# A change to a kernel

A Trainium2 kernel in raw Bass. Each change is traced through the code before it is run; then its result is given, and at the end why.

## The inputs

From the reference program:

~~~python
D_MODEL = 1024
BATCH = 1
SEQ = 256
DEPTH = 1
N_ATTN_HEADS = 8
HEAD_DIM = 64
D_ATTN = N_ATTN_HEADS * HEAD_DIM
MOBA_BLOCK = 256
MOBA_TOPK = 3
Q_CHUNK = 16
N_BUCKETS = 32
MAX_EXACT = N_BUCKETS // 2
MAX_DISTANCE = 128
D_LRU = D_MODEL // 2
N_LRU_BLOCKS = 8
LRU_BLOCK = D_LRU // N_LRU_BLOCKS
LRU_CONV_W = 4
LRU_C = 8.0
D_MIX = D_ATTN + D_LRU
D_IN_PROJ = 3 * D_ATTN + 2 * D_LRU
D_FF = 2816
FFN_CONV_W = 3
RMS_EPS = 1e-6
DEPTH_2 = 2
GRID_W = 64
NA_HEADS = 16
NA_HEAD_DIM = D_MODEL // NA_HEADS
NA_WIN_H = 8
NA_WIN_W = 16
MLA_HEADS = 16
MLA_Q_LORA = D_MODEL // 4
MLA_KV_LORA = D_MODEL // 8
MLA_NOPE = 64
MLA_ROPE = 32
MLA_V = 64
ROPE_THETA = 10000.0
Q_BLOCK = 128
FFN_DIM = 2816
N_EXPERTS = 8
TOP_K = 2
EXPERT_DIM = 1792
NORM_EPS = 1e-6
_drawn_inputs = setup_inputs
def setup_inputs(seed=0):
    out = dict(first_inputs(seed))
    for name, value in second_inputs(seed + 1).items():
        if name != "x":
            out[name + "_2"] = value
    return out
def setup_inputs(seed=0):
    import zlib
    import numpy as np
    out = dict(_drawn_inputs(seed))
    spreads = {}
    factors = {'b_r': 8.0,
     'b_i': 8.0,
     'b_conv_ffn': 3.061,
     'b_ada_2': 3.505,
     'na_rpb_2': 8.0,
     'mla_q_norm_2': 8.0,
     'mla_w_uq_2': 3.033,
     'mla_kv_norm_2': 8.0,
     'final_norm_2': 5.568}
    for name, (base, spread) in spreads.items():
        noise = np.random.default_rng([zlib.crc32(name.encode()), seed]).standard_normal(out[name].shape)
        drawn = base * np.exp(spread * noise) if base else spread * noise
        out[name] = __import__('jax').numpy.asarray(drawn.astype(out[name].dtype))
    for name, factor in factors.items():
        out[name] = (out[name] * factor).astype(out[name].dtype)
    return out
~~~

## The kernel

This version passes the check below. Parts that the changes do not touch are left out, as marked.

~~~python
import math
from contextlib import ExitStack
import numpy as np
import concourse.bass as bass
from concourse import mybir
F32 = mybir.dt.float32
F32R = mybir.dt.float32r
I32 = mybir.dt.int32
ALU = mybir.AluOpType
ACT = mybir.ActivationFunctionType
AXX = mybir.AxisListType.X
P = 128
S = 256
NT = S // P
D = 1024
KT = D // P
EPS = 1e-6
HD = 64
H1 = 8
DA = H1 * HD
DL = D // 2
LT = DL // P
NBK = 32
CW = 4
FF = 2816
FT = FF // P
GU_STEPS = FT // 2
DN_CHUNKS = FT // 2
H2 = 16
GW = 64
GR = S // GW
RPB_H, RPB_W = 15, 31
# ... lines 33 to 35 left out
NE = 8
# ... lines 37 to 42 left out
CHUNK = 2048
NRAW, NSPLIT, NADA = 4, 2, 2
MOE_RAW, MOE_SPLIT = NRAW + NADA, NSPLIT + 1
NHM = 4
N_PASS = 15
W_IN = 0
W_OUT = W_IN + 10
W_UP = W_OUT + 4
W_DOWN = W_UP + 2 * GU_STEPS
W_QKV = W_DOWN + DN_CHUNKS
W_NAO = W_QKV + 12
W_GU = W_NAO + 4
W_DN2 = W_GU + 2 * GU_STEPS
W_MDN = W_DN2 + DN_CHUNKS
W_UQ = W_MDN + 2
W_UKV = W_UQ + 2
W_MLO = W_UKV + 1
# ... lines 60 to 69 stand in the diff
        [("c", 8), ("g_pre_mix", 8), ("g_pre_ffn", 8), ("w_conv_lru", 16), ("b_conv_lru", 4), ("b_r", 4),
         ("b_i", 4), ("lam", 4), ("q_norm", 2), ("kv_norm", 1), ("b_conv_ffn", 44)],
        [("b_ada", 96)],
# ... lines 73 to 75 left out
    at = 0
# ... lines 77 to 86 left out
C_ID, C_IOTA, C_TRI, C_ONE = 0, 128, 256, 384
# ... lines 88 to 94 left out
def shape_constants():
# ... lines 96 to 101 left out
    col, key = (GW - 1 - i % GW)[:, None], np.arange(GW)[None, :]
    first = np.clip(col - 8, 0, GW - 16)
# ... lines 104 to 108 left out
    for at, f in ((C_COS, np.cos), (C_SIN, np.sin)):
# ... lines 110 to 125 left out
TURN_BANK = {s: 4 if s in (1, 3) else 0 for s in STAGES}
# ... lines 127 to 130 left out
class ExpertChunk:
    def __init__(self, base, reg=None, per=0):
        assert per % MOE_RAW == 0 and per % MOE_SPLIT == 0
        self.n = base if reg is None else base + reg * per
        at, part = base % MOE_RAW, base % MOE_SPLIT
# ... lines 136 to 143 left out
class Chain:
    def __init__(self, eng, sem):
        self.eng, self.sem, self.n = eng, sem, 0
    def count(self):
        return self.n
    def mark(self, ins):
        ins.then_inc(self.sem, 1)
        self.n += 1
        return self.count()
    def after(self, mark):
        self.eng.wait_ge(self.sem, mark)
    def link(self, ins):
        self.after(self.mark(ins))
def blocks(nc, a, out):
    ctx = ExitStack()
    with ctx:
        base = [(nc.sbuf_base + 63) // 64 * 64]
        def at(name, cols, dt=F32, offset=None, parts=P):
            if offset is None:
                offset = base[0]
                base[0] += (cols * 4 + 31) // 32 * 32
                assert base[0] <= nc.sbuf_usable_end, (name, base[0], nc.sbuf_usable_end)
            t = nc.alloc_sbuf_tensor_at(name, [parts, cols], dt, offset=offset)
            return t.ap() if hasattr(t, "ap") and callable(t.ap) else t[:, :]
        def room(cols):
            o = base[0]
            base[0] += cols * 4
            assert base[0] <= nc.sbuf_usable_end, base[0]
            return o
        sems = {}
        def sem(name):
            if name not in sems:
                sems[name] = ctx.enter_context(nc.semaphore(name))
            return sems[name]
# ... lines 178 to 180 left out
        ada_at = room(NADA * CHUNK)
        ada = at("ada", NADA * CHUNK, offset=ada_at).rearrange("p (s n) -> p s n", s=NADA)
        x = at("x", NT * D).rearrange("p (t n) -> p t n", t=NT)
        xn_at = room(NT * D)
        xn = at("xn", NT * D, offset=xn_at).rearrange("p (t n) -> p t n", t=NT)
        ahi_flat, alo_flat = at("ahi", KT * S, F32R), at("alo", KT * S, F32R)
        ahi, alo = (f.rearrange("p (k s) -> p k s", k=KT) for f in (ahi_flat, alo_flat))
# ... lines 188 to 194 stand in the diff
        vecs = at("vecs", VEC_COLS)
        cst = at("cst", C_ALL)
        small = at("small", 256)
        mod = at("mod", 4 * KT)
        hm = at("hm", NHM * S).rearrange("p (r s) -> p r s", r=NHM)
        union = base[0]
        here = [union]
        def u(name, cols, dt=F32, parts=P):
            o = here[0]
            here[0] += (cols * 4 + 31) // 32 * 32
            assert here[0] <= nc.sbuf_usable_end, (name, here[0], nc.sbuf_usable_end)
# ... lines 206 to 212 stand in the diff
            sbf = u(f"scores{tag}", 2 * 512).rearrange("p (r n) -> p r n", r=2)
            pbf = u(f"probs{tag}", 3 * 512).rearrange("p (r n) -> p r n", r=3)
            ptb = u(f"probsT{tag}", 2 * 512).rearrange("p (r n) -> p r n", r=2)
            return sbf, pbf, ptb
        here[0] = union
        core1 = core_buffers("1")
        qT1 = u("qT1", LT * S).rearrange("p (k s) -> p k s", k=LT)
        kT1 = u("kT1", LT * S).rearrange("p (k s) -> p k s", k=LT)
# ... lines 221 to 233 stand in the diff
        kT2 = u("kT2", KT * S).rearrange("p (k s) -> p k s", k=KT)
        v2 = u("v2", NT * D).rearrange("p (t n) -> p t n", t=NT)
        HB = H2 // 2
        bias2 = [u("bias2a", HB * 512), at("bias2b", HB * 512, offset=ada_at)]
        bias2 = [b.rearrange("p (h t n) -> p h t n", h=HB, t=NT) for b in bias2]
        here[0] = union
# ... lines 240 to 246 left out
        here[0] = union
# ... lines 248 to 271 left out
        core = {1: core1, 2: core2, 3: core3}
        ps = ctx.enter_context(nc.psum_tensor("ps", [P, 8, 512], F32))
        ident = cst[:, C_ID:C_ID + P]
        ones = cst[:, C_ONE:C_ONE + P]
# ... lines 276 to 288 left out
        def vec(name):
            _, _, n, col = VEC[name]
            return vecs[:, col:col + n]
        scratch = nc.dram_tensor("rel_table", [H1, 512], F32).ap()
# ... lines 293 to 345 left out
        hi_done, lo_done, mm_done = sem("hi_done"), sem("lo_done"), sem("mm_done")
        moe_hi, moe_lo, moe_mm = sem("moe_hi"), sem("moe_lo"), sem("moe_mm")
        ada_used = sem("ada_used")
        def attention_plan(n):
            causal = n == 1
            seg = [(0, 0, P), (1, P, S)] if causal else [(0, 0, S), (1, S, S)]
# ... lines 352 to 356 left out
        def _(sp):
            def load(c):
# ... lines 359 to 362 left out
                sp.dma_start(view(raws[ck.slot], k, n), dram_chunk(c)).then_inc(raw_in[ck.slot], 16)
            def load_expert(c, src, reg=None, per=0):
                ck = ExpertChunk(c, reg, per)
                if ck.first_use and ck.slot >= NRAW:
                    sp.wait_ge(sem("roped"), 1)
                elif ck.first_use:
                    sp.wait_ge(lo_done, 2 * (W_MOE + c - NRAW + 1))
                else:
                    sp.wait_ge(moe_lo, ck.n + 1)
                    if reg is not None:
                        sp.sem_inc(sem("sync_step"), 1)
                k, n = expert_shape(c)
                sp.dma_start(view(raws[ck.slot], k, n), src).then_inc(moe_in[ck.slot], 16)
            def load_ada(layer, j):
                g = layer * ADA_CHUNKS + j
                sp.wait_ge(ada_used, g + 1)
                part, k = j // KT, j % KT
# ... lines 380 to 397 stand in the diff
                return gu + c
            sp.dma_start(x, a["x"][0].rearrange("(t p) n -> p t n", p=P)).then_inc(sem("x_in"), 16)
            sp.dma_start(cst, a["consts"]).then_inc(sem("cst_in"), 16)
# ... lines 401 to 406 stand in the diff
                    rp = a["na_rpb_2"]
                    first = (hb * HB * RPB_H + i + 7 - r) * RPB_W + 15 - (GW - 1)
                    src = bass.AP(rp.tensor, rp.offset + first, [[1, GW], [RPB_H * RPB_W, HB], [1, GW]])
                    dst = bias2[hb][GW * (r % 2):GW * (r % 2) + GW, :, r // 2, i * GW:(i + 1) * GW]
                    sp.dma_start(dst, src).then_inc(sem(f"bias2_in{hb}"), 16)
            for c in range(at_, W_GU):
                load(c)
# ... lines 414 to 420 stand in the diff
            for c in range(at_, W_MOE):
                load(c)
            gu = a["moe_w_gu_2"][0].rearrange("e (k p) n -> p e k n", p=P)
            dn = a["moe_w_down_2"][0].rearrange("e (k p) n -> p e k n", p=P)
            def expert_chunk(c, e):
                if c < 16:
                    j, part, half = c // 4, c % 4 // 2, c % 2
# ... lines 428 to 433 left out
            sp.wait_ge(sem("experts_known"), 1)
            sp.wait_ge(lo_done, 2 * W_MOE)
            sp.wait_ge(sem("roped"), 1)
# ... lines 437 to 452 left out
        def _(pe):
# ... lines 454 to 497 left out
            def output_projection(first, k_all, bhi, blo, s, gated=None, after=None):
                def outs(t):
                    return [(n * 512, 512, ps[:, 4 + 2 * t + n, :]) for n in range(2)]
                for c in range(k_all // 2 - 1):
                    if gated:
                        pe.wait_ge(gated, c + 1)
                    for q in range(2):
                        begin(first + c, q)
                        k = 2 * c + q
                        for t in range(NT):
                            m = rows_block(first + c, q, 2, D, k, k == 0, False, bhi, blo, t, outs(t))
                        done(m)
                    if after:
                        after(c)
                c = k_all // 2 - 1
                if gated:
                    pe.wait_ge(gated, c + 1)
                begin(first + c, 1)
                for t in range(NT):
                    for q in range(2):
                        m = rows_block(first + c, q, 2, D, 2 * c + q, False, q == 1, bhi, blo, t, outs(t))
                    if t == 0:
                        m.then_inc(sem("tile_done"), 1)
                m.then_inc(mm_done, 2)
                if after:
                    after(c)
            def gate_up(gu, stage):
                for j in range(GU_STEPS):
                    pe.wait_ge(sem(f"gu_free{stage}"), j + 1)
# ... lines 527 to 563 stand in the diff
                        if i >= 2:
                            pe.wait_ge(sem("a_exp" if before else "a_sfree"), HEADS0[n] + i - 1)
                        if before:
# ... lines 567 to 617 left out
            def lru_gates(c):
                if c == 2:
                    pe.wait_ge(sem("rel_read"), 1)
                if c == 4:
                    pe.wait_ge(sem("wri_in"), 1)
                    pe.wait_ge(sem("xc_ready"), LT)
# ... lines 624 to 631 left out
            def head(ap):
                return lambda h: ap[HD * (h % 2):HD * (h % 2) + HD, h // 2, :]
# ... lines 634 to 660 stand in the diff
            rows_form(W_UKV, 1, 2048, ahi[:, 2:3], alo[:, 2:3], lambda t: [(n * 512, 512, ps[:, 4 * t + n, :]) for n in range(4)])
            pe.wait_ge(sem("ktok_ready"), 1)
# ... lines 663 to 787 left out
        def _(act):
            def split(c):
                ck = Chunk(c)
                act.wait_ge(raw_in[ck.slot], 16 * ck.loads)
                same = c < NSPLIT or chunk_shape(c) == chunk_shape(c - NSPLIT)
                for q in range(2):
                    if c >= NSPLIT:
                        act.wait_ge(mm_done, 2 * (c - NSPLIT) + (q + 1 if same else 2))
                    act.activation(part_of(whi[ck.half], c, q), part_of(raws[ck.slot], c, q), ACT.Copy).then_inc(hi_done, 1)
# ... lines 797 to 891 left out
            def attention(n, scale, side=None):
                heads, causal, seg = attention_plan(n)
                biased = n != 3
                for i in range(-1 if side else 0, heads + 5):
                    if side and 0 <= i + 1 < heads:
                        side(i + 1)
                    if 0 <= i < heads:
                        act.wait_ge(sem("a_max"), HEADS0[n] + i + 1)
                        if i >= 3:
                            act.wait_ge(sem("a_turned"), HEADS0[n] + i - 2)
                        for s, (qt, col, w) in enumerate(seg):
                            src = core[n][0][:, i % 2, col:col + w] if biased else ps[:, i % 2, col:col + w]
                            m = act.activation(core[n][1][:, i % 3, col:col + w], src, ACT.Exp,
                                               scale=1.0 if biased else scale,
                                               bias=(mx if biased else nmx)[:, i, qt:qt + 1],
                                               accum_out=sume[:, i, qt:qt + 1])
                        m.then_inc(sem("a_exp"), 1)
                    h = i - 2
                    if 0 <= h < heads:
                        act.wait_ge(sem("a_turned"), HEADS0[n] + h + 1)
                        if h >= 2:
                            act.wait_ge(sem("a_pv"), HEADS0[n] + h - 1)
                        w = 384 if causal else 512
                        o, src = core[n][2][:, h % 2, 0:w], ps[:, 2 + h % 2, 0:w]
                        if biased:
                            run = P if causal else GW
                            o, src = o.rearrange("p (b n) -> p b n", n=run), reversed_in(src, run)
                        act.activation(o, src, ACT.Copy)\
                            .then_inc(sem("a_pT"), 1)
                    h = i - 4
                    if 0 <= h < heads and h % 2 == 1:
                        j = h // 2
                        act.wait_ge(sem("a_pv"), HEADS0[n] + h + 1)
                        act.activation(ahi[:, j], ps[:, 4 + j % 2, 0:S], ACT.Copy).then_inc(sem("a_ohi"), 1)
# ... lines 926 to 928 left out
            def gate_biases(layer):
                for g in range(2):
                    src = a["b_ada_2"][layer:layer + 1, (2 + 3 * g) * D:(3 + 3 * g) * D].broadcast_to([P, D])
                    act.dma_start(gate_row[layer][g], src).then_inc(sem("gbias_in"), 16)
            def down(first, chunks):
                for c in range(chunks - 1):
                    split(first + c + 2)
            for k in range(LT):
                act.wait_ge(sem("lru_v"), k + 1)
                act.activation(lru[4][:, k], lru[4][:, k], ACT.Sqrt).then_inc(sem("lru_sqrt"), 1)
            attention(1, 1.0)
            for k in range(LT):
                act.wait_ge(sem("lru_out"), k + 1)
                act.activation(ahi[:, LT + k], lru[0][:, k], ACT.Copy).then_inc(sem("lru_hi"), 1)
# ... lines 943 to 946 left out
            act.dma_start(gvec, a["g_post_ffn"][0:1, :].broadcast_to([P, D])).then_inc(sem("gvec_in"), 16)
            turned(1)
            gate_biases(0)
            def ffn_conv(j, s):
                taps, b = vec("w_conv_ffn2"), vec("b_conv_ffn")
                for h in range(2):
                    for f in range(2):
# ... lines 954 to 974 stand in the diff
            split(W_QKV + 1)
            turned(2)
            for c in range(12):
                split(W_QKV + c + 2)
                act.wait_ge(mm_done, 2 * (W_QKV + c + 1))
# ... lines 980 to 988 left out
                act.activation(o, i, ACT.Copy).then_inc(sem("qkv2_free"), 1)
            attention(2, 1.0)
            down(W_NAO, 4)
            norm(3)
# ... lines 993 to 999 stand in the diff
            turned(4)
            split(W_UQ)
            split(W_UQ + 1)
            act.wait_ge(mm_done, 2 * W_UQ)
            act.wait_ge(sem("aT_ready"), TURN0[4] + KT)
            act.wait_ge(sem("mla_down"), 1)
# ... lines 1006 to 1010 left out
            act.activation(stm[:, 0:2], ssm[:, 0:2], ACT.Sqrt, scale=1.0 / QL, bias=epsc).then_inc(sem("stdm"), 1)
            act.activation(stm[:, 2:4], ssm[:, 2:4], ACT.Sqrt, scale=1.0 / KVL, bias=epsc).then_inc(sem("stdm"), 1)
# ... lines 1013 to 1090 left out
        def _(ve):
            own = Chain(ve, sem("ve_own"))
            def split(c):
                ck = Chunk(c)
                for q in range(2):
                    ve.wait_ge(hi_done, 2 * c + q + 1)
                    ve.tensor_tensor(part_of(wlo[ck.half], c, q), part_of(raws[ck.slot], c, q),
                                     part_of(whi[ck.half], c, q).bitcast(F32), ALU.subtract).then_inc(lo_done, 1)
# ... lines 1099 to 1110 left out
            def turned(s, scale, shift=None, tiles=KT, between=None):
                for k in range(tiles):
# ... lines 1113 to 1115 left out
                    src = ps[:, TURN_BANK[s] + k // 2, k % 2 * S:(k % 2 + 1) * S]
# ... lines 1117 to 1120 left out
                    m.then_inc(sem("modulated"), 1)
                    if between is not None and k == 3:
                        between()
# ... lines 1124 to 1130 stand in the diff
                    m = ve.tensor_scalar(o, ada[:, g % NADA], ck, None, ALU.mult)
                else:
                    ve.wait_ge(ada_used, g + NADA)
                    m = ve.scalar_tensor_tensor(o, ada[:, g % NADA], ck, o, ALU.mult, ALU.add)
                m.then_inc(ada_used, 1)
            ve.memset(epsc, EPS).then_inc(sem("eps_set"), 1)
            ve.sem_inc(ada_used, NADA)
            ve.sem_inc(moe_lo, MOE_RAW)
            ve.sem_inc(sem("pr_ready1"), 1)
            ve.sem_inc(sem("pr_ready3"), 1)
            ve.sem_inc(sem("gu_free1"), 2)
            ve.sem_inc(sem("gu_free3"), 2)
            z1 = own.mark(ve.memset(wr, 0.0))
            own.after(z1)
            ve.memset(wi, 0.0).then_inc(sem("wri_zero"), 1)
# ... lines 1146 to 1175 left out
            for c in range(10):
                split(c + 2)
                if c < 2:
                    for f in range(2):
                        k = 2 * c + f
                        ve.wait_ge(sem("tap3"), 2 * c + 2)
                        src = ps[:, 4 + c, f * S:(f + 1) * S]
# ... lines 1183 to 1187 left out
                                own.link(m)
                        m.then_inc(sem("xc_ready"), 1)
                    ve.wait_ge(sem("xc_ready"), 2 * c + 2)
# ... lines 1191 to 1196 stand in the diff
                ve.wait_ge(sem("exp_a"), k + 1)
# ... lines 1198 to 1208 stand in the diff
                        sc = ps[:, i % 2, 0:w_all]
                        if bias:
                            if i >= 2:
                                ve.wait_ge(sem("a_exp"), HEADS0[n] + i - 1)
                            src = core[n][0][:, i % 2, 0:w_all]
                            if n == 2:
                                ve.wait_ge(sem("bias2_masked"), 1 + i // HB)
# ... lines 1216 to 1218 left out
                        else:
                            src = sc
# ... lines 1221 to 1234 left out
                    if 0 <= h < heads and h % 2 == 1:
                        j = h // 2
                        ve.wait_ge(sem("a_ohi"), HEADS0[n] // 2 + j + 1)
                        ve.tensor_tensor(alo[:, j], ps[:, 4 + j % 2, 0:S], ahi[:, j].bitcast(F32), ALU.subtract)\
                            .then_inc(sem("a_out"), 1)
# ... lines 1240 to 1245 stand in the diff
                ve.tensor_tensor(lru[0][:, k], lru[5][:, k], lru[1][:, k], ALU.mult).then_inc(sem("lru_out"), 1)
            ve.wait_ge(sem("bias1_in"), 32)
            attention(1, HD ** -0.5, lambda i: bias1[:, i, :], lru_late)
            for k in range(LT):
                ve.wait_ge(sem("lru_hi"), k + 1)
                own.mark(ve.tensor_tensor(alo[:, LT + k], lru[0][:, k], ahi[:, LT + k].bitcast(F32), ALU.subtract))
# ... lines 1252 to 1259 stand in the diff
                    ve.wait_ge(sem("std"), NT * RMS0[f"r{s}"] + t + 1)
                    own.link(ve.reciprocal(rstd[:, t:t + 1], std[:, t:t + 1]))
                    o = ps[:, 4 + 2 * t:6 + 2 * t, :].rearrange("p b n -> p (b n)")
                    own.link(ve.scalar_tensor_tensor(xn[:, t], o, rstd[:, t:t + 1], gvec, ALU.mult, ALU.mult))
                    ve.tensor_tensor(x[:, t], x[:, t], xn[:, t], ALU.add).then_inc(sem("x_ready"), 1)
            def residual_gate(s, first):
                gate = gate_row[(s - 2) // 2][(s - 2) % 2]
                for t in range(NT):
                    if t == 0:
                        ve.wait_ge(sem("tile_done"), s + 1)
                    else:
                        ve.wait_ge(mm_done, 2 * first)
# ... lines 1272 to 1364 stand in the diff
            split(W_UQ + 1)
            ve.wait_ge(mm_done, 2 * W_UQ)
# ... lines 1367 to 1370 left out
            m.then_inc(sem("mla_down"), 1)
            ve.wait_ge(sem("mla_down"), 1)
# ... lines 1373 to 1376 left out
            for t in range(NT):
                own.mark(ve.tensor_scalar(xn[:, t, 0:QL], xn[:, t, 0:QL], rsm[:, t:t + 1], None, ALU.mult))
                ve.tensor_scalar(xn[:, t, QL:QL + KVL], xn[:, t, QL:QL + KVL], rsm[:, 2 + t:3 + t], None, ALU.mult)\
# ... lines 1380 to 1385 stand in the diff
            shape = [P, NT, NH3, 16]
            qr = qtok[:, :, :, HD:QKW].rearrange("p t h (i two) -> p t h i two", two=2)
            trig = [cst[:, at_:at_ + 32].rearrange("p (t o i) -> p t o i", t=NT, o=1).broadcast_to(shape)
# ... lines 1389 to 1397 left out
            ve.sem_inc(sem("roped"), 1)
# ... lines 1399 to 1564 left out
        def _(po):
            def turned(s, tiles=KT):
                for k in range(tiles):
                    po.wait_ge(sem("aT_hi"), TURN0[s] + k + 1)
                    po.tensor_tensor(alo[:, k], hm[:, k % NHM], ahi[:, k].bitcast(F32), ALU.subtract)\
                        .then_inc(sem("aT_ready"), 1)
            def attention(n):
                heads, causal, seg = attention_plan(n)
                for h in range(heads):
                    po.wait_ge(sem("a_rsum"), HEADS0[n] + h + 1)
                    for qt, col, w in seg:
# ... lines 1576 to 1603 stand in the diff
                mask = cst[:, C_NAM:C_NAM + GW].rearrange("p (o j) -> p o j", o=1).broadcast_to([P, HB * NT * GR, GW])
                v = bias2[hb].rearrange("p h t (i j) -> p (h t i) j", j=GW)
# ... lines 1606 to 1612 stand in the diff
            po.wait_ge(sem("mix_ready3"), 1)
            po.dma_start(rtr.rearrange("p (k e) -> p k e", k=KT), a["moe_w_router_2"][0].rearrange("(k p) e -> p k e", p=P))\
                .then_inc(sem("router_dma"), 16)
            po.dma_start(final_scale, a["final_norm_2"].rearrange("(o n) -> o n", o=1).broadcast_to([P, D])).then_inc(sem("final_in"), 16)
            po.wait_ge(sem("router_dma"), 16)
            po.sem_inc(sem("router_in"), 1)
            turned(5)
            def gathered_lo(count):
                po.wait_ge(sem("hc_hi"), count)
                po.tensor_tensor(hclo, hc, hchi.bitcast(F32), ALU.subtract).then_inc(sem("hc_ready"), 1)
            po.wait_ge(sem("experts_known"), 1)
# ... lines 1624 to 1660 left out
~~~

## The check

Each version is built for the chip and then run in the instruction-level simulator with its race detector on. The run must end, and the outputs must be finite and agree with the reference within bounds. A version can fail by a data race, a semaphore race, a deadlock, NaN or inf, wrong values, a read of memory that it has not written, or a refusal by the build. The simulator fills memory that was never written with NaN and refuses most reads of bytes that still belong to an earlier tile.

## Change 1, to the kernel above

~~~diff
--- before.py
+++ after.py
@@ -60,10 +60,10 @@
 W_MOE = W_MLO + 4
 ADA_CHUNKS = 24
 ADA_COLS = 2 * D
-ADA_MIX = 4
-ADA_EARLY = ADA_MIX + 1
-ADA_LATE = ADA_EARLY + GU_STEPS - 1
-SUM_AFTER = [2, 5, 9]
+ADA_FIRST = KT
+ADA_MIX = [[8, 9, 10], [0, 1, 2]]
+ADA_UP = [{2: 11, 5: 12, 8: 13}, {j: 3 + j for j in range(GU_STEPS)}]
+ADA_DOWN = 14
 VEC = {}
 def _plan_vectors():
     tiles = [
@@ -188,7 +188,8 @@
         raws = [raw[:, s] for s in range(NRAW)] + [ada[:, s] for s in range(NADA)]
         whi = [whi2[:, s] for s in range(NSPLIT)] + [ahi_flat]
         wlo = [wlo2[:, s] for s in range(NSPLIT)] + [alo_flat]
-        gates = at("gates", 2 * D).rearrange("p (g n) -> p g n", g=2)
+        gates_at = room(2 * D)
+        gates = at("gates", 2 * D, offset=gates_at).rearrange("p (g n) -> p g n", g=2)
         gvec = at("gvec", D)
         gate_row = [[gates[:, 0], gates[:, 1]], [gates[:, 0], gvec]]
         final_scale = gates[:, 1]
@@ -206,7 +207,7 @@
             return at(name, cols, dt, offset=o, parts=parts)
         ghi = u("ghi", FT * S, F32R).rearrange("p (k s) -> p k s", k=FT)
         glo = u("glo", FT * S, F32R).rearrange("p (k s) -> p k s", k=FT)
-        acc = u("acc", 6 * D)
+        acc_first1 = u("acc_first1", ADA_COLS)
         cv = at("cv", 2 * 2 * 2 * S, offset=xn_at)[:, 0:4 * S].rearrange("p (h f s) -> p h f s", h=2, f=2)
         pr = at("pr", 4 * S, offset=xn_at + 4 * S * 4)[:, 0:2 * S].rearrange("p (f s) -> p f s", f=2)
         def core_buffers(tag):
@@ -221,13 +222,16 @@
         v1 = u("v1", NT * DA).rearrange("p (t n) -> p t n", t=NT)
         bias1 = u("bias1", H1 * 384).rearrange("p (h n) -> p h n", h=H1)
         lru = [u(f"lru{n}", LT * S).rearrange("p (k s) -> p k s", k=LT) for n in range(6)]
+        acc_mid = at("acc_mid", ADA_COLS, offset=here[0] - ADA_COLS * 4)
+        acc_ends = u("acc_ends", ADA_COLS)
+        acc = [[acc_ends, acc_mid, acc_ends], [acc_first1, acc_mid, acc_ends]]
         here[0] = union
         rows = u("rows", 4 * P).rearrange("p (n c) -> p n c", n=4)
         here[0] = base[0]
-        wr = at("wr", LT * P, offset=ada_at).rearrange("p (k c) -> p k c", k=LT)
-        wi = at("wi", LT * P, offset=ada_at + LT * P * 4).rearrange("p (k c) -> p k c", k=LT)
-        tbl = at("tbl", 512, offset=ada_at + 2 * LT * P * 4, parts=8)
-        relb = at("relb", H1, offset=ada_at + 2 * LT * P * 4 + 2048, parts=NBK)
+        wr = at("wr", LT * P, offset=gates_at).rearrange("p (k c) -> p k c", k=LT)
+        wi = at("wi", LT * P, offset=gates_at + LT * P * 4).rearrange("p (k c) -> p k c", k=LT)
+        tbl = at("tbl", 512, offset=gates_at + 2 * LT * P * 4, parts=8)
+        relb = at("relb", H1, offset=gates_at + 2 * LT * P * 4 + 2048, parts=NBK)
         here[0] = union
         core2 = core_buffers("2")
         qT2 = u("qT2", KT * S).rearrange("p (k s) -> p k s", k=KT)
@@ -380,18 +384,19 @@
                 src = a["w_ada_2"][layer][k * P:(k + 1) * P, part * ADA_COLS:(part + 1) * ADA_COLS]
                 sp.dma_start(ada[:, g % NADA], src).then_inc(ada_in[g % NADA], 16)
             def load_ffn(gu, layer):
-                sp.wait_ge(sem(f"ada_free{layer}"), 1)
-                load_ada(layer, 0)
+                if layer:
+                    sp.wait_ge(sem("ada_free1"), 1)
                 for c in range(NRAW):
-                    load_ada(layer, 1 + c)
+                    if c < len(ADA_MIX[layer]):
+                        load_ada(layer, ADA_MIX[layer][c])
                     load(gu + c)
                 for j in range(GU_STEPS):
                     load(gu + NRAW + 2 * j)
                     load(gu + NRAW + 2 * j + 1)
-                    if ADA_EARLY + j < ADA_LATE:
-                        load_ada(layer, ADA_EARLY + j)
+                    if j in ADA_UP[layer]:
+                        load_ada(layer, ADA_UP[layer][j])
                 c = 2 * GU_STEPS + NRAW
-                for j in range(ADA_LATE, ADA_CHUNKS):
+                for j in range(ADA_DOWN, ADA_CHUNKS):
                     load(gu + c)
                     load_ada(layer, j)
                     c += 1
@@ -401,6 +406,8 @@
             sp.wait_ge(sem("rows_in"), 16 * ROW_DMAS)
             for c in range(W_UP):
                 load(c)
+                if NRAW <= c < NRAW + ADA_FIRST:
+                    load_ada(0, c - NRAW)
             at_ = load_ffn(W_UP, 0)
             def load_bias2(hb, r):
                 for i in range(GR):
@@ -414,7 +421,7 @@
                 n = c - (W_QKV + NRAW)
                 if n == 0:
                     sp.wait_ge(mm_done, 2 * W_QKV)
-                    sp.wait_ge(sem("gate_sum0"), 2)
+                    sp.wait_ge(ada_used, NADA + ADA_CHUNKS)
                 if 0 <= n < 2 * GR:
                     load_bias2(n // GR, n % GR)
             at_ = load_ffn(W_GU, 1)
@@ -527,37 +534,26 @@
                     for part in range(2):
                         columns_form(gu + 2 * j + part, [ps[:, 2 * (j % 2) + part, f * S:(f + 1) * S] for f in range(2)], ahi, alo,
                                      TURN0[stage] if j == part == 0 else None)
-            def modulation(layer):
-                def columns(n0, part):
-                    for n in range(KT):
-                        m = pe.matmul(ps[:, 0, n0 + n:n0 + n + 1], acc[:, (part * KT + n) * P:(part * KT + n + 1) * P],
-                                      ones[:, 0:1], start=True, stop=True)
-                    m.then_inc(sem(f"mod_turned{layer}"), 1)
-                def gate(g, n, bank):
-                    col = (2 + 3 * g) * D + n * 512
-                    pe.matmul(ps[:, bank, :], ones, acc[:, col:col + 512], start=True, stop=True).then_inc(sem(f"gate_sum{layer}"), 1)
-                def after(c):
-                    if c not in SUM_AFTER:
-                        return
-                    part = SUM_AFTER.index(c)
-                    pe.wait_ge(ada_used, NADA + ADA_CHUNKS * layer + KT * (part + 1))
-                    if part == 0:
-                        pe.wait_ge(sem(f"gu_free{1 + 2 * layer}"), GU_STEPS + 2)
-                        columns(0, 0)
-                        columns(KT, 1)
-                    elif part == 1:
-                        gate(0, 0, 1)
-                        gate(0, 1, 2)
-                        columns(2 * KT, 3)
-                    else:
-                        columns(3 * KT, 4)
-                        gate(1, 0, 3)
-                        pe.wait_ge(sem(f"gate_read{layer}"), 1)
-                        gate(1, 1, 1)
-                return after
-            def attention(n, q_ap, k_ap, v_ap, before=None):
+            def sum_columns(layer, seg, bank):
+                pe.wait_ge(ada_used, NADA + ADA_CHUNKS * layer + KT * (seg + 1))
+                for n in range(2 * KT):
+                    src, at_ = acc[layer][seg], n * P
+                    if seg:
+                        part = 3 + n // KT
+                        src, at_ = acc[layer][part // 2], part % 2 * D + n % KT * P
+                    m = pe.matmul(ps[:, bank, n:n + 1], src[:, at_:at_ + P], ones[:, 0:1], start=True, stop=True)
+                m.then_inc(sem(f"mod_sum{layer}"), 1)
+            def sum_gate(layer, g, bank):
+                part = 2 + 3 * g
+                for n in range(2):
+                    col = part % 2 * D + n * 512
+                    m = pe.matmul(ps[:, bank + n, :], ones, acc[layer][part // 2][:, col:col + 512], start=True, stop=True)
+                m.then_inc(sem(f"gate_sum{layer}"), 1)
+            def attention(n, q_ap, k_ap, v_ap, before=None, also=None):
                 heads, causal, seg = attention_plan(n)
                 for i in range(-1 if before else 0, heads + 3):
+                    if also:
+                        also(i)
                     if before and i + 1 < heads:
                         before(i + 1)
                     if 0 <= i < heads:
@@ -634,27 +630,47 @@
             attention(1, head(qT1), head(kT1), lambda h, kt: v1[:, kt, HD * h:HD * h + HD])
             pe.wait_ge(sem("mix_ready"), 1)
             output_projection(W_OUT, KT, ahi, alo, 0)
+            sum_columns(0, 0, 3)
             transposes(1)
+            pe.wait_ge(sem("mod_read0"), 1)
             gate_up(W_UP, 1)
-            output_projection(W_DOWN, FT, ghi, glo, 1, sem("gT_ready1"), modulation(0))
-            pe.wait_ge(sem("gate_read0"), 2)
+            output_projection(W_DOWN, FT, ghi, glo, 1, sem("gT_ready1"))
+            pe.wait_ge(sem("gu_free1"), GU_STEPS + 2)
+            sum_columns(0, 2, 0)
+            pe.wait_ge(sem("mod_read0"), 2)
             transposes(2)
             projection(W_QKV, 12, 8, "qkv2", 2)
             pe.wait_ge(sem("qkv2_free"), 12)
-            attention(2, head(qT2), head(kT2), lambda h, kt: v2[:, kt, HD * h:HD * h + HD])
+            def gates2(i):
+                if i == 1:
+                    sum_gate(0, 0, 6)
+                elif i == 9:
+                    pe.wait_ge(sem("gate_read0"), 1)
+                    sum_gate(0, 1, 6)
+            attention(2, head(qT2), head(kT2), lambda h, kt: v2[:, kt, HD * h:HD * h + HD], None, gates2)
             pe.wait_ge(sem("mix_ready2"), 1)
             output_projection(W_NAO, KT, ahi, alo, 2)
             transposes(3)
             gate_up(W_GU, 3)
-            output_projection(W_DN2, FT, ghi, glo, 3, sem("gT_ready3"), modulation(1))
-            pe.wait_ge(sem("gate_read1"), 2)
+            def shifts4(c):
+                if c == 1:
+                    pe.wait_ge(sem("gu_free3"), GU_STEPS + 2)
+                    sum_columns(1, 0, 0)
+            output_projection(W_DN2, FT, ghi, glo, 3, sem("gT_ready3"), shifts4)
+            sum_columns(1, 2, 1)
+            pe.wait_ge(sem("mod_read1"), 2)
             transposes(4)
             for c in range(2):
                 n = MLA_DN // 2
                 rows_form(W_MDN + c, KT, n, ahi, alo, lambda t: [(0, n, ps[:, 4 + t + 2 * c, 0:n])], TURN0[4] if c == 0 else None)
+            pe.wait_ge(sem("mla_down"), 1)
+            sum_gate(1, 0, 4)
+            sum_gate(1, 1, 6)
             transposes("m", 3)
             pe.wait_ge(sem("aT_ready"), TURN0["m"] + 3)
             for c in range(2):
+                if c == 1:
+                    pe.wait_ge(sem("gate_read1"), 2)
                 rows_form(W_UQ + c, 2, 768, ahi, alo,
                           lambda t: [(n * 384, 384, ps[:, 4 * c + 2 * t + n, 0:384]) for n in range(2)])
             pe.wait_ge(sem("uq_read"), 2)
@@ -954,21 +970,34 @@
                         k = (1 - h) * FT + f + 2 * j
                         m = act.activation(cv[:, h, f], ps[:, 2 * s + h, f * S:(f + 1) * S], ACT.Identity,
                                            scale=taps[:, k:k + 1], bias=b[:, k:k + 1])
-                m.then_inc(sem("tap2"), 1)
-                act.wait_ge(sem("conv_done"), j + 1)
-                act.activation(cv[:, 0], cv[:, 0], ACT.Gelu_apprx_tanh).then_inc(sem("gelu_done"), 1)
-            def gate_up(gu, stage):
+                        m.then_inc(sem("tap2"), 1)
+            def gated_hi(j, stage):
+                act.wait_ge(sem(f"pr_ready{stage}"), j + 2)
+                act.activation(ghi[:, 2 * j:2 * j + 2, :], pr, ACT.Copy).then_inc(sem(f"pr_hi{stage}"), 1)
+            def gate_up_conv(gu):
                 for j in range(GU_STEPS):
                     split(gu + 2 * j + 2)
+                    if j:
+                        act.wait_ge(sem("conv_done"), j)
+                        act.activation(cv[:, 0], cv[:, 0], ACT.Gelu_apprx_tanh).then_inc(sem("gelu_done"), 1)
+                        gated_hi(j - 1, 1)
                     split(gu + 2 * j + 3)
                     act.wait_ge(mm_done, 2 * (gu + 2 * j + 2))
-                    act.wait_ge(sem(f"pr_ready{stage}"), j + 1)
-                    if stage == 1:
-                        ffn_conv(j, j % 2)
-                    else:
-                        act.activation(cv[:, 0].rearrange("p f s -> p (f s)"), ps[:, 2 * (j % 2), :], ACT.Silu)\
-                            .then_inc(sem("silu_done"), 1)
-            gate_up(W_UP, 1)
+                    ffn_conv(j, j % 2)
+                act.wait_ge(sem("conv_done"), GU_STEPS)
+                act.activation(cv[:, 0], cv[:, 0], ACT.Gelu_apprx_tanh).then_inc(sem("gelu_done"), 1)
+                gated_hi(GU_STEPS - 1, 1)
+            def gate_up_silu(gu):
+                for j in range(GU_STEPS):
+                    split(gu + 2 * j + 2)
+                    if j:
+                        gated_hi(j - 1, 3)
+                    act.wait_ge(mm_done, 2 * (gu + 2 * j + 1))
+                    act.activation(cv[:, 0].rearrange("p f s -> p (f s)"), ps[:, 2 * (j % 2), :], ACT.Silu)\
+                        .then_inc(sem("silu_done"), 1)
+                    split(gu + 2 * j + 3)
+                gated_hi(GU_STEPS - 1, 3)
+            gate_up_conv(W_UP)
             down(W_DOWN, DN_CHUNKS)
             residual_rms(1, W_QKV)
             norm(2)
@@ -993,7 +1022,7 @@
             split(W_GU + 1)
             turned(3)
             gate_biases(1)
-            gate_up(W_GU, 3)
+            gate_up_silu(W_GU)
             down(W_DN2, DN_CHUNKS)
             norm(4)
             split(W_MDN + 1)
@@ -1124,7 +1153,7 @@
             def modulate_part(layer, j):
                 g = layer * ADA_CHUNKS + j
                 part, k = j // KT, j % KT
-                o = acc[:, part * ADA_COLS:(part + 1) * ADA_COLS]
+                o = acc[layer][part]
                 ck = vec("c")[:, k:k + 1]
                 ve.wait_ge(ada_in[g % NADA], 16 * (g // NADA + 1))
                 if k == 0:
@@ -1191,6 +1220,8 @@
                     ve.sem_inc(sem("in_free"), 1)
                 if c == 4:
                     decay()
+                if c >= 2:
+                    modulate_part(0, c - 2)
             ve.wait_ge(sem("in_free"), 10)
             ve.sem_inc(sem("qkv_ready"), 1)
             for k in range(LT):
@@ -1198,11 +1229,11 @@
                 own.link(ve.tensor_tensor(lru[5][:, k], lru[2][:, k], lru[2][:, k], ALU.mult))
                 own.link(ve.scalar_tensor_tensor(lru[4][:, k], lru[5][:, k], 1.0, lru[4][:, k], ALU.add, ALU.mult))
                 ve.tensor_scalar(lru[4][:, k], lru[4][:, k], -1.0, 0.0, ALU.mult, ALU.max).then_inc(sem("lru_v"), 1)
-            for k in range(LT):
-                own.link(ve.tensor_tensor(lru[3][:, k], lru[3][:, k], lru[0][:, k], ALU.mult))
-            def attention(n, scale, bias=None, late=None):
+            def attention(n, scale, bias=None, late=None, also=None):
                 heads, causal, seg = attention_plan(n)
                 for i in range(heads + 5):
+                    if also:
+                        also(i)
                     if i < heads:
                         ve.wait_ge(sem("a_score"), HEADS0[n] + i + 1)
                         w_all = 384 if causal else 512
@@ -1240,6 +1271,7 @@
                     if late and 0 <= i - 1 < LT:
                         late(i - 1)
             def lru_late(k):
+                own.link(ve.tensor_tensor(lru[3][:, k], lru[3][:, k], lru[0][:, k], ALU.mult))
                 ve.wait_ge(sem("lru_sqrt"), k + 1)
                 own.link(ve.tensor_tensor(lru[3][:, k], lru[3][:, k], lru[4][:, k], ALU.mult))
                 own.link(ve.tensor_tensor_scan(lru[5][:, k], lru[2][:, k], lru[3][:, k], 0.0, ALU.mult, ALU.add))
@@ -1252,8 +1284,6 @@
             own.after(own.count())
             ve.wait_ge(sem("a_out"), HEADS0[2] // 2)
             ve.sem_inc(sem("mix_ready"), 1)
-            ve.wait_ge(sem("mix_ready"), 1)
-            ve.sem_inc(sem("ada_free0"), 1)
             def residual_norm(s, loads):
                 ve.wait_ge(sem("gvec_in"), 16 * loads)
                 for t in range(NT):
@@ -1272,93 +1302,115 @@
                     o = ps[:, 4 + 2 * t:6 + 2 * t, :].rearrange("p b n -> p (b n)")
                     own.link(ve.tensor_tensor(xn[:, t], o, gate, ALU.mult))
                     ve.tensor_tensor(x[:, t], x[:, t], xn[:, t], ALU.add).then_inc(sem("x_ready"), 1)
-            def down(first, chunks, layer=None, j=0, end=ADA_CHUNKS, also=None):
+            def down(first, chunks, layer=None, pieces=(), also=None):
                 for c in range(chunks):
                     if also:
                         also(c)
                     if c < chunks - 1:
                         split(first + c + 2)
-                    if layer is not None and j + c < end:
-                        modulate_part(layer, j + c)
-            down(W_OUT, 4, 0, 0, ADA_MIX)
+                    if c < len(pieces):
+                        modulate_part(layer, pieces[c])
+            def shifts(layer, n):
+                ve.wait_ge(sem(f"mod_sum{layer}"), n + 1)
+                b = vec("b_ada")[:, layer * 6 * KT:(layer + 1) * 6 * KT]
+                bank = (0 if n else 3) if layer == 0 else n
+                for two in range(2):
+                    part = 3 * n + two
+                    m = own.mark(ve.scalar_tensor_tensor(
+                        mod[:, (2 * n + two) * KT:(2 * n + two + 1) * KT], ps[:, bank, two * KT:(two + 1) * KT],
+                        float(two), b[:, part * KT:(part + 1) * KT], ALU.add, ALU.add))
+                own.after(m)
+                ve.sem_inc(sem(f"mod_read{layer}"), 1)
+            def gate_rows(layer, g, bank):
+                ve.wait_ge(sem("gbias_in"), 32 * (layer + 1))
+                ve.wait_ge(sem(f"gate_sum{layer}"), g + 1)
+                o = gate_row[layer][g]
+                ve.tensor_tensor(o, o, ps[:, bank:bank + 2, :].rearrange("p b n -> p (b n)"), ALU.add)\
+                    .then_inc(sem(f"gate_read{layer}"), 1)
+            down(W_OUT, 4, 0, ADA_MIX[0])
             residual_norm(0, 1)
             norm(1)
+            shifts(0, 0)
             turned(1, vec("g_pre_ffn"), between=lambda: split(W_UP + 1))
-            for j in range(ADA_MIX, ADA_EARLY):
-                modulate_part(0, j)
             def taps(j):
-                ve.wait_ge(sem("tap2"), j + 1)
                 w01 = vec("w_conv_ffn01")
                 for d in (1, 2):
                     for h in range(2):
                         for f in range(2):
                             k = (2 - d) * 2 * FT + (1 - h) * FT + f + 2 * j
+                            if d == 1:
+                                ve.wait_ge(sem("tap2"), 4 * j + 2 * h + f + 1)
                             m = own.mark(ve.scalar_tensor_tensor(
                                 cv[:, h, f, d:S], ps[:, 2 * (j % 2) + h, f * S:f * S + S - d], w01[:, k:k + 1],
                                 cv[:, h, f, d:S], ALU.mult, ALU.add))
                     own.after(m)
                 ve.sem_inc(sem("conv_done"), 1)
                 ve.sem_inc(sem("gu_free1"), 1)
-            def gated(j):
-                ve.wait_ge(sem("silu_done"), j + 1)
-                up = ps[:, 2 * (j % 2) + 1, :].rearrange("p (f s) -> p f s", f=2)
-                ve.wait_ge(sem("pr_free3"), j + 1)
-                own.link(ve.tensor_tensor(pr, cv[:, 0], up, ALU.mult))
-                ve.sem_inc(sem("pr_ready3"), 1)
-                ve.sem_inc(sem("gu_free3"), 1)
-            def gate_up(gu, stage, layer):
+            def product(j, stage):
+                if stage == 1:
+                    ve.wait_ge(sem("gelu_done"), j + 1)
+                    other = cv[:, 1]
+                else:
+                    ve.wait_ge(sem("silu_done"), j + 1)
+                    ve.wait_ge(mm_done, 2 * (W_GU + 2 * j + 2))
+                    other = ps[:, 2 * (j % 2) + 1, :].rearrange("p (f s) -> p f s", f=2)
+                if j:
+                    ve.wait_ge(sem(f"gT_ready{stage}"), j)
+                ve.tensor_tensor(pr, cv[:, 0], other, ALU.mult).then_inc(sem(f"pr_ready{stage}"), 1)
+                if stage == 3:
+                    ve.wait_ge(sem("pr_ready3"), j + 2)
+                    ve.sem_inc(sem("gu_free3"), 1)
+            def gated_lo(j, stage):
+                ve.wait_ge(sem(f"pr_hi{stage}"), j + 1)
+                ve.tensor_tensor(glo[:, 2 * j:2 * j + 2, :], pr, ghi[:, 2 * j:2 * j + 2, :].bitcast(F32), ALU.subtract)\
+                    .then_inc(sem(f"gT_ready{stage}"), 1)
+            def gate_up_conv(gu):
                 for j in range(GU_STEPS):
                     split(gu + 2 * j + 2)
+                    if j:
+                        product(j - 1, 1)
+                    if j in ADA_UP[0]:
+                        modulate_part(0, ADA_UP[0][j])
+                    if j:
+                        gated_lo(j - 1, 1)
                     split(gu + 2 * j + 3)
-                    if stage == 1:
-                        taps(j)
-                    if ADA_EARLY + j < ADA_LATE:
-                        modulate_part(layer, ADA_EARLY + j)
-                    if stage == 3:
-                        gated(j)
-            def modulation(layer):
-                ve.wait_ge(sem(f"mod_turned{layer}"), 4)
-                b = vec("b_ada")[:, layer * 6 * KT:(layer + 1) * 6 * KT]
-                for n, part in enumerate((0, 1, 3, 4)):
-                    m = own.mark(ve.scalar_tensor_tensor(mod[:, n * KT:(n + 1) * KT], ps[:, 0, n * KT:(n + 1) * KT],
-                                                         1.0 if n % 2 else 0.0, b[:, part * KT:(part + 1) * KT], ALU.add, ALU.add))
-                own.after(m)
-            def gate_rows(layer, g):
-                ve.wait_ge(sem("gbias_in"), 32 * (layer + 1))
-                for n in range(2):
-                    ve.wait_ge(sem(f"gate_sum{layer}"), 2 * g + n + 1)
-                    o = gate_row[layer][g][:, n * 512:(n + 1) * 512]
-                    m = ve.tensor_tensor(o, o, ps[:, 1 + (2 * g + n) % 3, :], ALU.add)
-                m.then_inc(sem(f"gate_read{layer}"), 1)
-            def modulate(layer):
-                def also(c):
-                    if c == SUM_AFTER[1] + 2:
-                        gate_rows(layer, 0)
-                    elif c == DN_CHUNKS - 1:
-                        modulation(layer)
-                        gate_rows(layer, 1)
-                return also
-            gate_up(W_UP, 1, 0)
-            down(W_DOWN, DN_CHUNKS, 0, ADA_LATE, also=modulate(0))
+                    taps(j)
+                product(GU_STEPS - 1, 1)
+                gated_lo(GU_STEPS - 1, 1)
+            def gate_up_silu(gu):
+                for j in range(GU_STEPS):
+                    split(gu + 2 * j + 2)
+                    if j:
+                        gated_lo(j - 1, 3)
+                    if j in ADA_UP[1]:
+                        modulate_part(1, ADA_UP[1][j])
+                    split(gu + 2 * j + 3)
+                    product(j, 3)
+                gated_lo(GU_STEPS - 1, 3)
+            gate_up_conv(W_UP)
+            down(W_DOWN, DN_CHUNKS, 0, range(ADA_DOWN, ADA_CHUNKS))
             residual_norm(1, 2)
+            shifts(0, 1)
             norm(2)
             turned(2, mod[:, KT:2 * KT], mod[:, 0:KT], between=lambda: split(W_QKV + 1))
             for c in range(12):
                 split(W_QKV + c + 2)
-            attention(2, HD ** -0.5, lambda i: bias2[i // HB][:, i % HB].rearrange("p t n -> p (t n)"))
+            def gates2(i):
+                if i in (3, 11):
+                    gate_rows(0, i // 8, 6)
+            attention(2, HD ** -0.5, lambda i: bias2[i // HB][:, i % HB].rearrange("p t n -> p (t n)"), also=gates2)
             ve.wait_ge(sem("a_out"), HEADS0[3] // 2)
             ve.sem_inc(sem("mix_ready2"), 1)
             ve.wait_ge(sem("mix_ready2"), 1)
             ve.sem_inc(sem("ada_free1"), 1)
-            down(W_NAO, 4, 1, 0, ADA_MIX)
+            down(W_NAO, 4, 1, ADA_MIX[1])
             residual_gate(2, W_GU)
             norm(3)
             turned(3, mod[:, 3 * KT:4 * KT], mod[:, 2 * KT:3 * KT], between=lambda: split(W_GU + 1))
-            for j in range(ADA_MIX, ADA_EARLY):
-                modulate_part(1, j)
-            gate_up(W_GU, 3, 1)
-            down(W_DN2, DN_CHUNKS, 1, ADA_LATE, also=modulate(1))
+            gate_up_silu(W_GU)
+            down(W_DN2, DN_CHUNKS, 1, range(ADA_DOWN, ADA_CHUNKS), lambda c: shifts(1, 0) if c == 3 else None)
             residual_gate(3, W_MDN)
+            shifts(1, 1)
             norm(4)
             turned(4, mod[:, KT:2 * KT], mod[:, 0:KT], between=lambda: split(W_MDN + 1))
             split(W_UQ)
@@ -1380,6 +1432,8 @@
                     .then_inc(sem("xn_ready"), 1)
             own.after(own.count())
             turned("m", vecs[:, VEC["q_norm"][3]:VEC["q_norm"][3] + 3], None, 3)
+            gate_rows(1, 0, 4)
+            gate_rows(1, 1, 6)
             split(W_UKV)
             split(W_MLO)
             ve.wait_ge(sem("uq_read"), 2)
@@ -1576,28 +1630,10 @@
                         v = core[n][1][:, h % 3, col:col + w]
                         m = po.tensor_scalar(v, v, rsum[:, h, qt:qt + 1], 1.0, ALU.mult, ALU.mult)
                     m.then_inc(sem("a_norm"), 1)
-            def gate_up(stage):
-                for j in range(GU_STEPS):
-                    if stage == 1:
-                        po.wait_ge(sem("gelu_done"), j + 1)
-                        if j:
-                            po.wait_ge(sem("gT_ready1"), j)
-                        po.tensor_tensor(pr, cv[:, 0], cv[:, 1], ALU.mult).then_inc(sem("pr_ready1"), 1)
-                    po.wait_ge(sem(f"pr_ready{stage}"), j + 2)
-                    o = ghi[:, 2 * j:2 * j + 2, :]
-                    po.tensor_copy(o, pr).then_inc(sem(f"pr_hi{stage}"), 1)
-                    po.wait_ge(sem(f"pr_hi{stage}"), j + 1)
-                    po.tensor_tensor(glo[:, 2 * j:2 * j + 2, :], pr, o.bitcast(F32), ALU.subtract)\
-                        .then_inc(sem(f"gT_ready{stage}"), 1)
-                    if stage == 3:
-                        po.wait_ge(sem("gT_ready3"), j + 1)
-                        po.sem_inc(sem("pr_free3"), 1)
             po.wait_ge(sem("eps_set"), 1)
-            po.sem_inc(sem("pr_free3"), 1)
             turned(0)
             attention(1)
             turned(1)
-            gate_up(1)
             turned(2)
             for hb in range(2):
                 po.wait_ge(sem(f"bias2_in{hb}"), 16 * GR * GR)
@@ -1606,7 +1642,6 @@
                 po.tensor_tensor(v, v, mask, ALU.add).then_inc(sem("bias2_masked"), 1)
             attention(2)
             turned(3)
-            gate_up(3)
             turned(4)
             turned("m", 3)
             attention(3)
~~~

### Trace

**Step 1. The hunks, in order.**
- Constants: `ADA_MIX`, `ADA_UP` and `ADA_DOWN` replace `ADA_EARLY`, `ADA_LATE` and `SUM_AFTER`.
- `gates_at` names the gates region. `acc` (6*D) is replaced by `acc_first1`, `acc_mid` and `acc_ends`. `wr`, `wi`, `tbl` and `relb` move from `ada_at` to `gates_at`.
- SP: ada chunks 0..7 of layer 0 load during `W_IN`; `ada_free0` is dropped; the bias2 load waits on `ada_used`.
- PE: `modulation` becomes `sum_columns` and `sum_gate`, using banks 3, 0, 6/7, then 0, 1, 4/5, 6/7.
- ACT: `tap2` is incremented once per (h, f); `gated_hi` takes over the Pool copy; gelu is delayed one step.
- VE: `product`, `gated_lo`, `shifts`, `gate_rows` and a finer `tap2` wait; the `lru[3]` product moves into `lru_late`.
- Pool: `gate_up` and `pr_free3` are removed.

**Step 2. Do the new accumulators overlap live data?**
- Offsets from `union`: ghi and glo end at 45056, and `acc_first1` is 45056..53248.
- Layout 1: core 14336, qT1/kT1/v1 to 26624, bias1 to 38912, lru to 63488. So `acc_mid` is 55296..63488 (lru[4] and lru[5]) and `acc_ends` is 63488..71680.
- Layout 2: bias2a ends at 38912 + 16384 = 55296, exactly below `acc_mid`.
- `acc_mid` is first written at chunk 8, in `down(W_OUT, 4, 0, ADA_MIX[0])`, after `lru_hi` was waited for, hence after `lru_out`. The lru rows are dead by then.
- `acc_first1` is first written after attention 2, when bias2a is dead.
- `acc_ends` holds part 0, then part 2 from chunk 16. `shifts(0, 0)` has waited for `mod_sum0` by then, so the sum of part 0 is done.

**Step 3. Do the ada counts work?**
- SP loads g = 0..7 after `load(4)`..`load(11)`. Slot g % 2 needs `ada_used` ≥ g + 1.
- VE starts from 2 and runs `modulate_part(0, c - 2)` for c = 2..9. For g = 7 the wait is 8, met after part 5, at c = 7, which needs only `split(9)`. No cycle.
- The order on both sides is 0..7, 8..10, 11..13, 14..23. Layer 1 runs 0..2, 3..13, 14..23.
- Who prepares `vec("c")` stands in left-out lines; nothing printed contradicts the earlier read.

**Step 4. The moved small buffers.** `wr` and `wi` take 4096 bytes, `tbl` 2048, and `relb` 32 at +6144, inside 8192. The gates bytes are next written by `gate_biases(0)`, after `turned(1)`, long after attention 1 consumed the bias table. No clash.

**Step 5. The modulation sums.**
- `sum_columns(0, 0, 3)`: bank 3 was last read in attention 1, and PE waits `mod_read0` ≥ 1 before `gate_up` rewrites it.
- `sum_columns(0, 2, 0)` waits `gu_free1` ≥ 13 = 2 + 11. `shifts` reads bank 0, and PE waits `mod_read0` ≥ 2 before `transposes(2)`.
- Attention 2 uses banks 0..5 in the printed lines, so the gates in 6 and 7 are free. PE issues at i = 1 and 9, VE reads at i = 3 and 11, and `gate_read0` ≥ 1 separates them. The later `mix_ready2` follows an `a_out` wait that postdates the read at i = 11, so `W_NAO` may reuse bank 6.
- Layer 1: bank 0 at c = 1 after `gu_free3` ≥ 13, bank 1 after the projection, `mod_read1` ≥ 2 before `transposes(4)`. The gates go to banks 4..7 after `mla_down`, and `W_UQ` c = 1 waits `gate_read1` ≥ 2. Part of what ACT does behind its `mla_down` wait is left out; the ordering shown is consistent.

**Step 6. The silu stage.**
- j = 0: ACT waits chunk 0's `mm_done` and writes cv[:, 0] from bank 0 while PE fills bank 1. `product(0, 3)` waits `silu_done` 1 and both chunks, then makes `pr_ready3` 2 (it started at 1). `gated_hi(0)` needs 2.
- j = 5: ACT's silu comes after `gated_hi(4)`, which waited `pr_ready3` ≥ 6, so cv is free. `product(5)` waits `gT_ready3` ≥ 5, behind `pr_hi3` ≥ 5, so pr is free.
- j = 10: the last `gated_hi` and `gated_lo` follow the loop, giving 11 `gT_ready3`, as PE needs.

**Step 7. The conv stage's SBUF side.** At j, gelu(j−1) waits `conv_done` ≥ j, `product(j-1, 1)` waits `gelu_done` ≥ j, and `gated_hi(j-1)` waits `pr_ready1` ≥ j + 1 before ACT's next `ffn_conv` overwrites cv. The counts close at j = 1, 5 and 10, and the tail does step 10.

**Step 8. The conv stage's PSUM side: can ACT and VE be in one bank together?**
- ACT, per (h, f): `act.activation(cv[:, h, f], ps[:, 2 * s + h, f * S:(f + 1) * S], ...)`, now with `m.then_inc(sem("tap2"), 1)` inside the f loop.
- VE at d = 1: `ve.wait_ge(sem("tap2"), 4 * j + 2 * h + f + 1)`, then a read of `ps[:, 2 * (j % 2) + h, f * S:f * S + S - d]`.
- j = 0, h = 0: S = 256 floats, so f = 0 and f = 1 are the two halves of one 2 KiB bank, bank 0. After ACT's f = 0, `tap2` is 1 and VE may read bank 0, columns 0..254. ACT's next instruction reads bank 0, columns 256..511. Both span all 128 partitions, and no wait orders the two.
- h = 1: `tap2` = 3 frees VE for bank 1 while ACT reads bank 1's second half.
- j = 5 gives banks 2 and 3 with waits 21..24; j = 10 gives banks 0 and 1 with 41..44. The pattern repeats every trip.
- The removed `ve.wait_ge(sem("tap2"), j + 1)` met an increment placed after all four ACT reads, so it kept the engines apart. The convolution in `W_IN` still waits `tap3` ≥ 2c + 2 before reading either half of its bank.
- The Trainium skill's PSUM page says two engines on one bank and quadrant at once collide, reads against reads and disjoint columns included, with wrong data and an error.
- The cv bytes are safe: VE touches only the (h, f) part that ACT has finished. The conflict is in the bank alone.

**Step 9. The remaining hunks.**
- `lru_late` multiplies lru[3] by lru[0] for slice k before that slice of lru[0] is replaced, with `own.link` between. Fine.
- `load_bias2` waits `mm_done` 2·W_QKV, past the last read of glo, and `ada_used` 26, past the last use of ada.
- The removed `pr_free3` and `ada_free0` have no printed waiters left.
- `gate_rows` reads two PSUM banks as a single operand, with its other input in SBUF: legal.

**Step 10. Weighing.** Accumulator overlays, counts and moved waits close. The open fault is Step 8: the finer `tap2` lets VE read a PSUM bank while ACT reads its other half. It arises at the first feed-forward step and nothing orders it on any schedule. The forecast is a PSUM bank conflict; the doubt is whether the check counts two reads of one bank.

Verdict before the run: it fails with a data race (chance of passing: 30 in 100).

### Result

The version failed with a data race.

~~~text
PsumBankConflict: PSUM bank conflict (core 0): DVE READ(ps) and the earlier Activation READ(ps) both use PSUM bank 0, partitions 0-31, and nothing orders them: the earlier instruction is Activation instruction #159 and engine DVE is only synchronized with Activation instructions through #158.
Prior Instruction I-6832 : ACT Activation out=[dt.float32@cv_67_set+256:[[2048, 128], [1, 256]]] in=[dt.float32@ps_set+256:[[4096, 128], [1, 256]], dt.float32@vecs_59_set+82:[[331, 128], [1, 1]], dt.float32@vecs_59_set+310:[[331, 128], [1, 1]], 0] func=ActivationFunctionType.Identity  update:S[tap2]++1
Current Instruction I-8514 : DVE TensorScalarPtr wait:S[tap2]>=1 out=[dt.float32@cv_67_set+1:[[2048, 128], [1, 255]]] in=[dt.float32@ps_set:[[4096, 128], [1, 255]], dt.float32@vecs_59_set+265:[[331, 128], [1, 1]], dt.float32@cv_67_set+1:[[2048, 128], [1, 255]]] op0=AluOpType.mult reverse0=False op1=AluOpType.add reverse1=False apply_transpose=False is_tensor_scalar_addr=False is_scalar_tensor_tensor=True is_tensor_tensor_scan=False negate_second_output=False  update:S[ve_own]++1
~~~

## Trying a fix

Step 8 of the trace found it. The message's wait `S[tap2]>=1` is j = h = f = 0: DVE reads bank 0 from column 0 while Activation instruction #159 reads the same bank at `ps_set+256`. One repair is to make the wait count both halves of bank h.

~~~diff
--- before.py
+++ after.py
@@ -1340,5 +1340,5 @@
                             k = (2 - d) * 2 * FT + (1 - h) * FT + f + 2 * j
                             if d == 1:
-                                ve.wait_ge(sem("tap2"), 4 * j + 2 * h + f + 1)
+                                ve.wait_ge(sem("tap2"), 4 * j + 2 * h + 2)
                             m = own.mark(ve.scalar_tensor_tensor(
                                 cv[:, h, f, d:S], ps[:, 2 * (j % 2) + h, f * S:f * S + S - d], w01[:, k:k + 1],
~~~

At j the wait is 4j + 2 for h = 0 and 4j + 4 for h = 1, so ACT has left the bank before VE enters it; ACT may then read only the other bank of the pair. ACT's four increments per trip wait for nothing of VE's same trip, so no cycle arises, and the last count is 44. SBUF is unchanged. The risk is a second fault hidden so far, above all where the late gate sums meet left-out lines. Chance of passing: 80 in 100.

The patched version passed the check.

The pass confirms the wait for both halves; the patched version was not run on a chip. The patch cures the fault. It gives up only VE's start between a bank's two halves, while h = 0 still starts before ACT reads h = 1. The forecast's "wait for nothing of VE's same trip" is false: `gated_hi(j-1)` waits for `product(j-1, 1)`, which VE issues in trip j, but before `taps(j)`, so no cycle arises.

## Why change 1 failed

The deciding rule, in the Trainium skill's PSUM page and enforced by the message, is that two engines may not use one bank and quadrant at once, reads against reads and disjoint columns included. The earlier kernel incremented `tap2` once, after all four ACT reads, and waited `j + 1`. A chip would be harmed wherever the accesses overlap: that page reports a collision error and mostly wrong read data.

The trace in hindsight. Step 8 decided the case, and its recounted waits, 21 to 24 at j = 5 and 41 to 44 at j = 10, hold. The result settles step 10's doubt whether two reads of one bank count: they do. Step 3's source of `vec("c")` and part of what ACT does behind its `mla_down` wait (step 5) stand in left-out lines; the pass of the patched version met no objection there in the simulator, which settles nothing about the chip. No second fault showed.

To carry over. When a change splits one semaphore increment into several so that a second engine can start on PSUM earlier, check that every access the first engine still makes to that bank and quadrant is either counted by the second engine's wait or held back until the second engine has finished there, even if both only read and their columns differ.
